# A change to a kernel

A Trainium2 kernel in Tile. Each change is traced through the code before it is run; then its result is given, and at the end why.

## The inputs

From the reference program:

~~~python
D_MODEL = 2048
BATCH = 1
SEQ = 256
DEPTH = 1
CHUNK = 64
D_MIX = D_MODEL
D_A = D_MIX // 2
D_B = D_MIX - D_A
GROUP_DIM = 64
N_GROUPS_A = D_A // GROUP_DIM
N_GROUPS_B = D_B // GROUP_DIM
CONV_A_WIDTH = 3
CONV_B_WIDTH = 31
D_IN = 3 * D_A + 2 * D_B
D_FF = 4 * D_MODEL
EPS = 1e-6
HEAD_DIM = 128
H_A = 4
H_B = 6
H_C = 6
N_HEADS = H_A + H_B + H_C
H_SOFT = H_B + H_C
MIX_WIDTH = N_HEADS * HEAD_DIM
N_BRANCH = 3
D_FF_2 = -(-(8 * D_MODEL) // (3 * 256)) * 256
Q_BLOCK = 128
MOBA_BLOCK = 256
MOBA_TOPK = 3
MOBA_Q_CHUNK = 32
DILATIONS = ((128, 1), (512, 4), (2048, 16))
BAND_BLOCK = 128
N_BUCKETS = 32
MAX_DISTANCE = 2048
RMS_EPS = 1e-6
NEG_INF = -1e30
_drawn_inputs = setup_inputs
def setup_inputs(seed=0):
    out = dict(first_inputs(seed))
    for name, value in second_inputs(seed + 1).items():
        if name != "x":
            out[name + "_2"] = value
    return out
def setup_inputs(seed=0):
    import zlib
    import numpy as np
    out = dict(_drawn_inputs(seed))
    spreads = {}
    factors = {'ln_b_gain': 5.358,
     'ln_b_bias': 6.458,
     'mix_post_gain': 3.519,
     'mlp_pre_gain': 4.043,
     'mlp_post_gain': 4.452,
     'g_mix_2': 8.0,
     'q_gain_2': 8.0,
     'k_gain_2': 8.0,
     'g_ffn_2': 6.31}
    for name, (base, spread) in spreads.items():
        noise = np.random.default_rng([zlib.crc32(name.encode()), seed]).standard_normal(out[name].shape)
        drawn = base * np.exp(spread * noise) if base else spread * noise
        out[name] = __import__('jax').numpy.asarray(drawn.astype(out[name].dtype))
    for name, factor in factors.items():
        out[name] = (out[name] * factor).astype(out[name].dtype)
    return out
~~~

## The kernel

This version passes the check below. Lines that stand in the diff are not repeated here, as marked.

~~~python
import math
import numpy as np
import concourse.bass as bass
import concourse.tile as tile
from concourse import mybir
from concourse.masks import make_identity
F32 = mybir.dt.float32
FR = mybir.dt.float32r
AF = mybir.ActivationFunctionType
ALU = mybir.AluOpType
AX = mybir.AxisListType
PSUM = bass.MemoryType.PSUM
P = 128
D = 2048
S = 256
NT = 2
C = 512
NC4 = 4
D_FF = 8192
D_FF2 = 5632
EPS = 1e-6
NEG = -1e30
SCALE = 128.0 ** -0.5
BVEC = 384
# ... lines 25 to 31 stand in the diff
    stp = tc.tile_pool(name="stp", bufs=N_STAGE)
    rp = tc.tile_pool(name="rp", bufs=N_RING)
    ap = tc.tile_pool(name="ap", bufs=N_A4)
    tp_ = tc.tile_pool(name="tp", bufs=2)
    sp = tc.tile_pool(name="sp", bufs=8)
    pa = tc.tile_pool(name="pa", bufs=4, space=PSUM)
# ... lines 38 to 44 stand in the diff
        return ap.tile(list(shape), dt, tag="a4", name=name)
    def t5(name, tag="t5", bufs=None, cols=C):
        return tmp.tile([P, cols], F32, tag=tag, name=name, **({"bufs": bufs} if bufs else {}))
    def sm(name, n=1):
        return sp.tile([P, 8], F32, tag="sm", name=name, bufs=24)[:, :n]
    def psa(name):
# ... lines 51 to 113 stand in the diff
                    base=0, channel_multiplier=1)
    past = cp.tile([P, 384], F32, name="past")
    G.memset(past, 1.0)
    G.affine_select(out=past[:, 0:256], in_=past[:, 0:256], pattern=[[1, 256]], compare_op=ALU.is_gt,
                    fill=0.0, base=0, channel_multiplier=-1)
    G.affine_select(out=past[:, 256:384], in_=past[:, 256:384], pattern=[[1, 128]], compare_op=ALU.is_gt,
                    fill=0.0, base=0, channel_multiplier=-1)
    relc = cp.tile([34, 12], F32, name="relc")
    nc.gpsimd.dma_start(relc[0:32, :], a["rel_bias_2"])
    nc.gpsimd.dma_start(relc[32:34, :], a["head_rows"])
# ... lines 124 to 139 stand in the diff
        rs = sm(f"rs_{name}", n)
        G.tensor_tensor(rs, ms, nhalf[:, :n], ALU.pow)
        return rs
    def total(cols, n, name):
        s = sm(f"tot_{name}")
        V.tensor_reduce(s, cols[:, :n], AX.X, ALU.add)
        return s
    def sumsq(src, acc, name):
        junk = t5(f"junk_{name}", tag="junk", bufs=1)
        A.activation(junk, src, AF.Square, accum_out=acc)
    def transp(src, name):
        ps = pst(f"tp_{name}")
        for i in range(4):
            T.transpose(ps[:, i * P:(i + 1) * P], src[:, i * P:(i + 1) * P], ident)
        return ps.rearrange("p (c t) -> p c t", c=4)
# ... lines 155 to 178 stand in the diff
                "(k p) c -> p k c", p=P))
# ... lines 180 to 195 stand in the diff
                for i in range(2):
# ... lines 197 to 203 stand in the diff
                ws = {g: load(g) for g in gs}
                for t in range(NT):
                    for g in gs:
# ... lines 207 to 213 stand in the diff
            t = a4(f"{name}_row{i}", shape=(P, 2, C))
            nc.gpsimd.dma_start(t, a[name][0, 1024 * i:1024 * (i + 1)].rearrange(
# ... lines 216 to 239 stand in the diff
            sg = t5(f"sg_{i}_{t}", tag="t5")
# ... lines 241 to 270 stand in the diff
            A.copy(cvT[i][:, :, t * P:(t + 1) * P], tps)
            if t == 1:
                acc = a4(f"ca{i}")
                ca[i] = acc
                for s in range(3):
                    for ct in range(4):
                        c8 = 4 * i + ct
                        wc = cT[:, C_CA + (2 - s) * 8 + c8:C_CA + (2 - s) * 8 + c8 + 1]
                        if s == 0:
                            V.tensor_scalar(acc[:, ct, :], cvT[i][:, ct, :], wc, None, ALU.mult)
# ... lines 281 to 410 stand in the diff
    acc = [a4(f"acc{n}", shape=(P, NT, C)) for n in range(NC4)]
    for p in range(1, 8):
        up(2 * p)
# ... lines 414 to 436 stand in the diff
            ss = sm(f"{nm}ss{i}{t}", 4)
            V.tensor_reduce(ss, sq.rearrange("p (h d) -> p h d", h=4), AX.X, ALU.add)
            rq = rstd(ss, 4, P, f"{nm}{i}{t}")
# ... lines 440 to 506 stand in the diff
            pr = t5(f"pr{i}{hh}", tag="s0", cols=384)
            st = sm(f"st{i}{hh}", 6)
            parts = ((slice(0, P), slice(P, S)), (slice(P, 384), slice(0, S)))
# ... lines 510 to 516 stand in the diff
            rd = sm(f"rd{i}{hh}", 2)
# ... lines 518 to 560 stand in the diff
                m = mg[n][:, t, :]
                if b == 0:
                    V.tensor_tensor(m, ps, gt[n, b][:, t, :], ALU.mult)
                else:
# ... lines 565 to 624 stand in the diff
        pair(2 * p)
        pair(2 * p + 1)
        down2(2 * p - 2, 2 * p)
# ... lines 628 to 633 stand in the diff
    df = np.maximum(d, 1).astype(f)
    large = 16 + (np.log(df / f(16)) / f(math.log(2048 / 16)) * f(16)).astype(np.int32)
    return np.where(d < 16, d, np.minimum(large, 31))
def _constants():
    d = 255 - np.arange(BVEC)
    b = _bucket(d)
    oh = np.zeros((34, BVEC), np.float32)
    ok = d >= 0
    oh[b[ok], np.nonzero(ok)[0]] = 1.0
    cnt = (d <= 128).astype(int) + (d % 4 == 0) + (d % 16 == 0)
    cnt = np.where(ok, cnt, 0)
    oh[32] = np.where(ok, 0.0, NEG)
    oh[33] = np.where(cnt > 0, np.log(np.maximum(cnt, 1)), NEG)
    rows = np.zeros((2, 12), np.float32)
    rows[0, :6] = 1.0
    rows[1, 6:] = 1.0
    return oh, rows
_INS = ['x', 'mix_pre_gain', 'w_in', 'conv_a_w', 'conv_b_w', 'conv_b_bias', 'ln_b_gain', 'ln_b_bias',
        'w_out', 'mix_post_gain', 'mlp_pre_gain', 'w_up', 'w_down', 'mlp_post_gain', 'g_mix_2', 'w_in_2',
        'q_gain_2', 'k_gain_2', 'w_branch_2', 'w_out_2', 'g_ffn_2', 'w_gu_2', 'w_down_2', 'rel_bias_2']
def kernel(**inputs):
    import concourse.bacc as bacc
    from concourse.bass_utils import run_bass_kernel_spmd
    nc = bacc.Bacc("TRN2", target_bir_lowering=False, num_devices=1)
    feed = {n: np.ascontiguousarray(inputs[n]) for n in _INS}
    feed["onehot"], feed["head_rows"] = _constants()
    arrays, aps = {}, {}
    for n, arr in feed.items():
        arrays[f"in_{n}_dram"] = arr
        aps[n] = nc.dram_tensor(f"in_{n}_dram", arr.shape, mybir.dt.from_np(arr.dtype), kind="ExternalInput").ap()
    aps["out"] = nc.dram_tensor("out_0_dram", (1, S, D), F32, kind="ExternalOutput").ap()
    with tile.TileContext(nc) as tc:
        tile_two_blocks(tc, aps)
    r = run_bass_kernel_spmd(nc, [arrays], core_ids=[0])
    return r.results[0]["out_0_dram"]
~~~

## The check

Each version is built for the chip and then run in the instruction-level simulator with its race detector on. The run must end, and the outputs must be finite and agree with the reference within bounds. A version can fail by a data race, a semaphore race, a deadlock, NaN or inf, wrong values, a read of memory that it has not written, or a refusal by the build. The simulator fills memory that was never written with NaN and refuses most reads of bytes that still belong to an earlier tile. Tile gives a tile its slot at its first write; tiles of one tag take their slots in the order in which the code first writes them, while other ready work may be reordered; a deadlock over slots is found when the kernel is built.

## Change 1, to the kernel above

~~~diff
--- before.py
+++ after.py
@@ -25,7 +25,10 @@
 N_RING = 7
 N_STAGE = 5
 N_A4 = 24
-BG_RATE = 1.0
+LAT = 3500.0
+CONV_PACE = 640.0
+POOL = (2, 5)
+EDGE = (1, 3, 5)
 def tile_two_blocks(tc, a):
     nc = tc.nc
     cp = tc.tile_pool(name="cp", bufs=1)
@@ -38,7 +41,8 @@
     pt = tc.tile_pool(name="pt", bufs=4, space=PSUM)
     dp = tc.tile_pool(name="dp", bufs=1, space=bass.MemoryType.DRAM)
     with cp as cp, stp as stp, rp as rp, ap as ap, tp_ as tp_, sp as sp, pa as pa, pt as pt, dp as dp:
-        _body(tc, nc, a, cp, stp, rp, ap, tp_, sp, pa, pt, dp)
+        with tc.manual_schedule(engines={mybir.EngineType.PE}):
+            _body(tc, nc, a, cp, stp, rp, ap, tp_, sp, pa, pt, dp)
 def _body(tc, nc, a, cp, stp, rp, ap, tmp, sp, pa, pt, dp):
     V, A, G, T = nc.vector, nc.scalar, nc.gpsimd, nc.tensor
     def a4(name, dt=F32, shape=(P, 4, S)):
@@ -51,63 +55,80 @@
         return pa.tile([P, C], F32, tag="acc", name=name)
     def pst(name):
         return pt.tile([P, C], F32, tag="pt", name=name)
-    queue = []
-    def bg(budget):
-        while queue and budget > 0:
+    clock = [0.0]
+    tasks = []
+    class Task:
+        def __init__(self, gen, delay=0.0):
+            self.gen, self.due, self.over = gen, clock[0] + delay, False
+        def step(self):
             try:
-                budget -= next(queue[0])
+                self.due = clock[0] + (next(self.gen) or 0.0)
             except StopIteration:
-                queue.pop(0)
-    def drain(gen=None):
-        while queue and (gen is None or gen in queue):
-            try:
-                next(queue[0])
-            except StopIteration:
-                queue.pop(0)
-    h = []
-    for n in range(NC4):
-        t = a4(f"x{n}", shape=(P, NT, C))
-        for tk in range(NT):
-            nc.scalar.dma_start(t[:, tk, :], a["x"][0, tk * P:(tk + 1) * P, n * C:(n + 1) * C])
-        h.append(t)
+                self.over = True
+    def spawn(gen, delay=0.0):
+        t = Task(gen, delay)
+        tasks.append(t)
+        if delay == 0:
+            run_due()
+        return t
+    def run_due():
+        for t in list(tasks):
+            while not t.over and t.due <= clock[0]:
+                t.step()
+        tasks[:] = [t for t in tasks if not t.over]
+    def advance(ns):
+        clock[0] += ns
+        run_due()
+    def need(cond):
+        while not cond():
+            live = [t for t in tasks if not t.over]
+            assert live
+            min(live, key=lambda t: t.due).step()
+        tasks[:] = [t for t in tasks if not t.over]
+    class Act:
+        def __init__(self, name):
+            self.name, self.tiles, self.done = name, None, set()
+        def part(self, tk):
+            if self.tiles is None:
+                self.tiles = (a4(f"{self.name}_hi", FR), a4(f"{self.name}_lo", FR))
+            sl = slice(tk * P, (tk + 1) * P)
+            return [x[:, :, sl] for x in self.tiles]
+        def full(self):
+            self.part(0)
+            return self.tiles
     ident = cp.tile([P, P], F32, name="ident")
     make_identity(nc, ident)
-    rows0 = tmp.tile([64, P], F32, tag="s0", name="rows0")
-    for i, nm in enumerate(("mix_pre_gain", "mlp_pre_gain", "g_mix_2", "g_ffn_2")):
+    gT = cp.tile([P, 64], F32, name="gT")
+    G_PRE, G_MLP, G_MIX2, G_FFN2 = 0, 16, 32, 48
+    C_BB, C_LG, C_LB, C_CA, C_QG, C_KG = 0, 8, 16, 24, 48, 60
+    rows_p = tmp.tile([16, P], F32, tag="s2", name="rows_p")
+    nc.scalar.dma_start(rows_p, a["mix_pre_gain"].rearrange("o (c p) -> (o c) p", p=P))
+    h = [a4(f"x{n}", shape=(P, NT, C)) for n in range(NC4)]
+    def load_x(n):
+        nc.sync.dma_start(h[n], a["x"][0, :, n * C:(n + 1) * C].rearrange("(t p) c -> p t c", p=P))
+    load_x(0)
+    nhalf = cp.tile([P, 8], F32, name="nhalf")
+    V.memset(nhalf, -0.5)
+    ps = pst("psg")
+    T.transpose(ps[:, :16], rows_p, ident[:16, :16])
+    V.tensor_copy(gT[:, 0:16], ps[:, :16])
+    rows0 = tmp.tile([48, P], F32, tag="s0", name="rows0")
+    for i, nm in enumerate(("mlp_pre_gain", "g_mix_2", "g_ffn_2")):
         nc.gpsimd.dma_start(rows0[16 * i:16 * i + 16, :], a[nm].rearrange("o (c p) -> (o c) p", p=P))
-    gT = cp.tile([P, 64], F32, name="gT")
-    ps = pst("psg0")
-    T.transpose(ps[:, :64], rows0, ident[:64, :64])
-    V.tensor_copy(gT, ps[:, :64])
-    G_PRE, G_MLP, G_MIX2, G_FFN2 = 0, 16, 32, 48
     rows1 = tmp.tile([72, P], F32, tag="s1", name="rows1")
-    r = 0
-    for nm in ("conv_b_bias", "ln_b_gain", "ln_b_bias"):
-        nc.gpsimd.dma_start(rows1[r:r + 8, :], a[nm].rearrange("o (c p) -> (o c) p", p=P))
-        r += 8
+    for i, nm in enumerate(("conv_b_bias", "ln_b_gain", "ln_b_bias")):
+        nc.gpsimd.dma_start(rows1[8 * i:8 * i + 8, :], a[nm].rearrange("o (c p) -> (o c) p", p=P))
     nc.gpsimd.dma_start(rows1[24:48, :], a["conv_a_w"].rearrange("o k (c p) -> (o k c) p", p=P))
     nc.gpsimd.dma_start(rows1[48:60, :], a["q_gain_2"][0])
     nc.gpsimd.dma_start(rows1[60:72, :], a["k_gain_2"][0])
-    cT = cp.tile([P, 72], F32, name="cT")
-    ps = pst("psg1")
-    T.transpose(ps[:, :72], rows1, ident[:72, :72])
-    V.tensor_copy(cT, ps[:, :72])
-    C_BB, C_LG, C_LB, C_CA, C_QG, C_KG = 0, 8, 16, 24, 48, 60
     rows2 = tmp.tile([124, 2, P], F32, tag="s2", name="rows2")
     cbw = a["conv_b_w"].rearrange("o k (c p) -> (o k c) p", p=P)
     for i in range(2):
         nc.gpsimd.dma_start(rows2[:, i, :], cbw[124 * i:124 * i + 124, :])
+    cT = cp.tile([P, 72], F32, name="cT")
     wbT = cp.tile([P, 248], F32, name="wbT")
-    ps = pst("psg2")
-    for i in range(2):
-        T.transpose(ps[:, 124 * i:124 * i + 124], rows2[:, i, :], ident[:124, :124])
-    V.tensor_copy(wbT, ps[:, :248])
     ones = cp.tile([P, P], F32, name="ones")
     G.memset(ones, 1.0)
-    eps_c = cp.tile([P, 4], F32, name="eps_c")
-    nhalf = cp.tile([P, 8], F32, name="nhalf")
-    G.memset(nhalf, -0.5)
-    G.memset(eps_c, EPS)
     stri = cp.tile([P, P], F32, name="stri")
     G.memset(stri, 1.0)
     G.affine_select(out=stri, in_=stri, pattern=[[-1, P]], compare_op=ALU.is_gt, fill=0.0,
@@ -124,16 +145,26 @@
     onehot = t5("onehot")
     nc.gpsimd.dma_start(onehot[0:34, :BVEC], a["onehot"])
     bias_dram = dp.tile([12, BVEC], F32, name="bias_dram")
-    ps = pst("psb")
-    T.matmul(ps[:12, :BVEC], relc, onehot[:34, :BVEC], start=True, stop=True)
-    bvec = t5("bvec", tag="t5b")
-    V.tensor_copy(bvec[:12, :BVEC], ps[:12, :BVEC])
-    nc.gpsimd.dma_start(bias_dram, bvec[:12, :BVEC])
-    skew = []
-    for i in range(12):
-        sk = dp.tile([P, BVEC], F32, name=f"skew{i}")
-        nc.gpsimd.dma_start(sk, bias_dram[i].partition_broadcast(P))
-        skew.append(sk)
+    skew = [dp.tile([P, BVEC], F32, name=f"skew{i}") for i in range(12)]
+    def constants():
+        ps = pst("psg0")
+        T.transpose(ps[:, :48], rows0, ident[:48, :48])
+        V.tensor_copy(gT[:, 16:64], ps[:, :48])
+        ps = pst("psg1")
+        T.transpose(ps[:, :72], rows1, ident[:72, :72])
+        V.tensor_copy(cT, ps[:, :72])
+        ps = pst("psg2")
+        for i in range(2):
+            T.transpose(ps[:, 124 * i:124 * i + 124], rows2[:, i, :], ident[:124, :124])
+        V.tensor_copy(wbT, ps[:, :248])
+        ps = pst("psb")
+        T.matmul(ps[:12, :BVEC], relc, onehot[:34, :BVEC], start=True, stop=True)
+        bvec = t5("bvec", tag="t5b")
+        V.tensor_copy(bvec[:12, :BVEC], ps[:12, :BVEC])
+        nc.gpsimd.dma_start(bias_dram, bvec[:12, :BVEC])
+        for i in range(12):
+            nc.gpsimd.dma_start(skew[i], bias_dram[i].partition_broadcast(P))
+        yield 0
     def rstd(ssq, n, width, name):
         ms = sm(f"ms_{name}", n)
         V.tensor_scalar(ms, ssq, 1.0 / width, EPS, ALU.mult, ALU.add)
@@ -155,24 +186,21 @@
     def split(src, hi, lo):
         A.copy(hi, src)
         V.tensor_tensor(lo, src, hi.bitcast(F32), ALU.subtract)
-    def gained(src, goff, n, tk, hi, lo, name):
+    def gained(src, goff, n, tk, act, name):
         tps = transp(src, name)
         m = tmp.tile([P, 4, P], F32, tag="gm", name=f"gm_{name}", bufs=2)
         g = gT[:, goff + 4 * n:goff + 4 * n + 4]
         V.tensor_tensor(m, tps, g.unsqueeze(2).to_broadcast([P, 4, P]), ALU.mult)
-        sl = slice(tk * P, (tk + 1) * P)
-        split(m, hi[:, :, sl], lo[:, :, sl])
-    def lhs(hi, lo):
-        return [(hi[i // 4][:, i % 4, :], lo[i // 4][:, i % 4, :]) for i in range(4 * len(hi))]
-    def hl(name):
-        return a4(f"{name}_hi", FR), a4(f"{name}_lo", FR)
+        split(m, *act.part(tk))
+        act.done.add(tk)
+    def lhs(acts):
+        return [(x, i) for x in acts for i in range(4)]
     jobs = [0]
-    def job(w, r0, c0, act, evac, stagger=False, rate=None):
+    def job(w, r0, c0, act, evac, stagger=False, pool=()):
         j = jobs[0]
         jobs[0] += 1
         K = len(act)
         pss = [psa(f"acc_{j}_{t}") for t in range(NT)]
-        ws = []
         def load(g):
             st = stp.tile([P, 2, C], F32, tag="st", name=f"st_{j}_{g}")
             nc.sync.dma_start(st, w[r0 + 2 * P * g:r0 + 2 * P * (g + 1), c0:c0 + C].rearrange(
@@ -180,16 +208,19 @@
             wh = rp.tile([P, 2, C], FR, tag="wh", name=f"wh_{j}_{g}")
             wl = rp.tile([P, 2, C], FR, tag="wl", name=f"wl_{j}_{g}")
             A.copy(wh, st)
-            V.tensor_tensor(wl, st, wh.bitcast(F32), ALU.subtract)
-            bg(rate if rate is not None else 1400)
+            (G if g in pool else V).tensor_tensor(wl, st, wh.bitcast(F32), ALU.subtract)
             return wh, wl
         def mm(t, k, wh, wl):
-            hi, lo = act[k]
+            x, c = act[k]
+            if t not in x.done:
+                need(lambda: t in x.done)
+            hi, lo = x.tiles
             sl = slice(t * P, (t + 1) * P)
             i = k % 2
-            T.matmul(pss[t], hi[:, sl], wh[:, i, :], start=(k == 0), stop=False)
-            T.matmul(pss[t], hi[:, sl], wl[:, i, :], start=False, stop=False)
-            T.matmul(pss[t], lo[:, sl], wh[:, i, :], start=False, stop=(k == K - 1))
+            T.matmul(pss[t], hi[:, c, sl], wh[:, i, :], start=(k == 0), stop=False)
+            T.matmul(pss[t], hi[:, c, sl], wl[:, i, :], start=False, stop=False)
+            T.matmul(pss[t], lo[:, c, sl], wh[:, i, :], start=False, stop=(k == K - 1))
+            advance(640.0)
         if not stagger:
             for g in range(K // 2):
                 wh, wl = load(g)
@@ -197,7 +228,7 @@
                     for t in range(NT):
                         mm(t, 2 * g + i, wh, wl)
             for t in range(NT):
-                evac(t, pss[t])
+                spawn(evac(t, pss[t]))
         else:
             for b0 in range(0, K // 2, 4):
                 gs = range(b0, min(b0 + 4, K // 2))
@@ -207,7 +238,7 @@
                         for i in range(2):
                             mm(t, 2 * g + i, *ws[g])
                     if gs[-1] == K // 2 - 1:
-                        evac(t, pss[t])
+                        spawn(evac(t, pss[t]))
     def gain_rows(name):
         out = []
         for i in range(2):
@@ -216,24 +247,38 @@
                 "(b c) -> b c", b=2).partition_broadcast(P))
             out.append(t)
         return [out[n // 2][:, n % 2, :] for n in range(NC4)]
-    xhl = [hl(f"xT{n}") for n in range(NC4)]
-    rs1 = []
-    for tk in range(NT):
-        ssq = sm(f"ssq_x{tk}", 4)
-        for n in range(NC4):
-            gained(h[n][:, tk, :], G_PRE, n, tk, *xhl[n], f"x{tk}{n}")
-            sumsq(h[n][:, tk, :], ssq[:, n:n + 1], f"x{tk}{n}")
-        rs1.append(rstd(total(ssq, 4, f"x{tk}"), 1, D, f"x{tk}"))
-    xact = lhs([t[0] for t in xhl], [t[1] for t in xhl])
+    xacts = [Act(f"xT{n}") for n in range(NC4)]
+    rs1 = [None, None]
+    def first(n):
+        if n > 0:
+            load_x(n)
+            yield 3000
+        for tk in range(NT):
+            gained(h[n][:, tk, :], G_PRE, n, tk, xacts[n], f"x{tk}{n}")
+    def stats():
+        for tk in range(NT):
+            ssq = sm(f"ssq_x{tk}", 4)
+            for n in range(NC4):
+                sumsq(h[n][:, tk, :], ssq[:, n:n + 1], f"x{tk}{n}")
+            rs1[tk] = rstd(total(ssq, 4, f"x{tk}"), 1, D, f"x{tk}")
+            yield 1500
+    for n in range(NC4):
+        tasks.append(Task(first(n), max(0.0, 5200.0 * (n - 1) + 100)))
+    tasks.append(Task(stats(), 15000.0))
+    tasks.append(Task(constants(), 19000.0))
+    xact = lhs(xacts)
     w_in = a["w_in"][0]
     keep = {}
     uT, cb, cvT, ca = {}, {}, {}, {}
-    yhl = {}
-    def ev_scaled(key, tag):
+    ya = [Act(f"ya{i}") for i in range(2)]
+    yb = [Act(f"yb{i}") for i in range(2)]
+    conv_ready = set()
+    def ev_scaled(key):
         def f(t, ps):
-            o = t5(f"{key}_{t}", tag=tag, bufs=2)
+            o = t5(f"{key}_{t}", tag="hold", bufs=2)
             A.activation(o, ps, AF.Copy, scale=rs1[t])
             keep[key, t] = o
+            yield 0
         return f
     def ev_gate(i):
         def f(t, ps):
@@ -241,30 +286,40 @@
             A.activation(sg, ps, AF.Sigmoid, scale=rs1[t])
             g = t5(f"g_{i}_{t}", tag="t5b")
             V.tensor_tensor(g, keep["val", t], sg, ALU.mult)
+            yield LAT
             tps = transp(g, f"g{i}{t}")
             if t == 0:
                 uT[i] = a4(f"uT{i}")
             A.copy(uT[i][:, :, t * P:(t + 1) * P], tps)
+            if t == 1:
+                conv_ready.add(i)
         return f
-    def conv_b(i):
-        u = uT[i]
-        acc = a4(f"cb{i}")
-        cb[i] = acc
-        for s in range(31):
-            for ct in range(4):
-                c8 = 4 * i + ct
-                wcol = wbT[:, (30 - s) * 8 + c8:(30 - s) * 8 + c8 + 1]
-                if s == 0:
-                    V.tensor_scalar(acc[:, ct, :], u[:, ct, :], wcol, cT[:, C_BB + c8:C_BB + c8 + 1],
-                                    ALU.mult, ALU.add)
-                else:
-                    V.scalar_tensor_tensor(acc[:, ct, s:], u[:, ct, :S - s], wcol, acc[:, ct, s:],
-                                           ALU.mult, ALU.add)
-                yield 400
+    def conv_b():
+        for i in range(2):
+            while i not in conv_ready:
+                yield 1500
+            u = [pst(f"u{i}{j}").rearrange("p (c t) -> p c t", c=2) for j in range(2)]
+            for j in range(2):
+                A.copy(u[j], uT[i][:, 2 * j:2 * j + 2, :])
+            acc = a4(f"cb{i}")
+            cb[i] = acc
+            for s in range(31):
+                for ct in range(4):
+                    c8 = 4 * i + ct
+                    wcol = wbT[:, (30 - s) * 8 + c8:(30 - s) * 8 + c8 + 1]
+                    if s == 0:
+                        V.tensor_scalar(acc[:, ct, :], u[ct // 2][:, ct % 2, :], wcol,
+                                        cT[:, C_BB + c8:C_BB + c8 + 1], ALU.mult, ALU.add)
+                    else:
+                        V.scalar_tensor_tensor(acc[:, ct, s:], u[ct // 2][:, ct % 2, :S - s], wcol,
+                                               acc[:, ct, s:], ALU.mult, ALU.add)
+                    yield CONV_PACE
+        yield from norm_b()
     def ev_v(i):
         def f(t, ps):
             cv = t5(f"cv_{i}_{t}", tag="t5")
             V.scalar_tensor_tensor(cv, ps, rs1[t], keep["c", t], ALU.mult, ALU.mult)
+            yield LAT
             tps = transp(cv, f"cv{i}{t}")
             if t == 0:
                 cvT[i] = a4(f"cvT{i}")
@@ -281,130 +336,135 @@
                         else:
                             V.scalar_tensor_tensor(acc[:, ct, s:], cvT[i][:, ct, :S - s], wc,
                                                    acc[:, ct, s:], ALU.mult, ALU.add)
+                    yield 2500
         return f
     def ev_b(i):
         def f(t, ps):
             b = t5(f"b_{i}_{t}", tag="t5")
             A.activation(b, ps, AF.Copy, scale=rs1[t])
+            yield LAT
             tps = transp(b, f"b{i}{t}")
-            sl = slice(t * P, (t + 1) * P)
             y = tmp.tile([P, 4, P], F32, tag="gm", name=f"ya_{i}_{t}", bufs=2)
-            V.tensor_tensor(y, tps, ca[i][:, :, sl], ALU.mult)
-            if t == 0:
-                yhl[i] = hl(f"ya{i}")
-            split(y, yhl[i][0][:, :, sl], yhl[i][1][:, :, sl])
+            V.tensor_tensor(y, tps, ca[i][:, :, t * P:(t + 1) * P], ALU.mult)
+            split(y, *ya[i].part(t))
+            ya[i].done.add(t)
         return f
-    for i in range(2):
-        job(w_in, 0, 3072 + C * i, xact, ev_scaled("val", "hold"))
-        job(w_in, 0, 4096 + C * i, xact, ev_gate(i))
-        queue.append(conv_b(i))
-    for i in range(2):
-        job(w_in, 0, 1024 + C * i, xact, ev_scaled("c", "hold"))
-        job(w_in, 0, 2048 + C * i, xact, ev_v(i))
-    for i in range(2):
-        job(w_in, 0, C * i, xact, ev_b(i))
+    def to_columns(cols, name):
+        ps = pst(name)
+        for t in range(NT):
+            dg = t5(f"dg_{name}{t}", tag="t5", cols=P)
+            V.tensor_scalar(dg, ident, cols[:, t:t + 1], None, ALU.mult)
+            T.matmul(ps[:, t * P:(t + 1) * P], ones, dg, start=True, stop=True)
+        return ps
+    def channel_sum(src, ps, i):
+        for t in range(NT):
+            for ct in range(4):
+                T.matmul(ps[:, t * 8 + 4 * i + ct:t * 8 + 4 * i + ct + 1], src[:, ct, t * P:(t + 1) * P],
+                         ones[:, 0:1], start=True, stop=True)
     def norm_b():
-        mu = pst("mu")
-        for c8 in range(8):
-            T.matmul(mu[:, :S], ones, cb[c8 // 4][:, c8 % 4, :], start=(c8 == 0), stop=(c8 == 7))
-        mus = t5("mus", tag="t5", cols=S)
-        A.activation(mus, mu[:, :S], AF.Copy, scale=1.0 / 1024)
-        yield 0
+        yield 1000
+        mp = pst("mu")
+        for i in range(2):
+            channel_sum(cb[i], mp, i)
+        mu = sm("mu", 2)
+        V.tensor_reduce(mu, mp[:, :16].rearrange("p (t c) -> p t c", t=2), AX.X, ALU.add)
+        V.tensor_scalar(mu, mu, 1.0 / 1024, None, ALU.mult)
+        yield 1000
+        mT = to_columns(mu, "muT")
+        for i in range(2):
+            V.tensor_tensor(cb[i], cb[i], mT[:, :S].unsqueeze(1).to_broadcast([P, 4, S]), ALU.subtract)
+        sq = []
+        for i in range(2):
+            sq.append(a4(f"sqb{i}"))
+            A.activation(sq[i], cb[i], AF.Square)
+        yield 4500
         var = pst("var")
         for i in range(2):
-            V.tensor_tensor(cb[i], cb[i], mus.unsqueeze(1).to_broadcast([P, 4, S]), ALU.subtract)
-            yield 1200
-        for i in range(2):
-            sq = a4(f"sqb{i}")
-            A.activation(sq, cb[i], AF.Square)
-            for t in range(NT):
-                for ct in range(4):
-                    T.matmul(var[:, t * 8 + 4 * i + ct:t * 8 + 4 * i + ct + 1], sq[:, ct, t * P:(t + 1) * P],
-                             ones[:, 0:1], start=True, stop=True)
-            yield 500
+            channel_sum(sq[i], var, i)
         vs = sm("vs", 2)
         V.tensor_reduce(vs, var[:, :16].rearrange("p (t c) -> p t c", t=2), AX.X, ALU.add)
         rs = rstd(vs, 2, 1024, "lnb")
-        rT = pst("rT")
-        for t in range(NT):
-            dg = t5(f"dg{t}", tag="t5", cols=P)
-            V.tensor_scalar(dg, ident, rs[:, t:t + 1], None, ALU.mult)
-            T.matmul(rT[:, t * P:(t + 1) * P], ones, dg, start=True, stop=True)
-        yield 500
-        rTs = t5("rTs", tag="t5", cols=S)
-        A.copy(rTs, rT[:, :S])
+        yield 2500
+        rT = to_columns(rs, "rT")
         for i in range(2):
-            V.tensor_tensor(cb[i], cb[i], rTs.unsqueeze(1).to_broadcast([P, 4, S]), ALU.mult)
-            yield 1200
-        for i in range(2):
+            V.tensor_tensor(cb[i], cb[i], rT[:, :S].unsqueeze(1).to_broadcast([P, 4, S]), ALU.mult)
             for ct in range(4):
                 c8 = 4 * i + ct
                 A.activation(cb[i][:, ct, :], cb[i][:, ct, :], AF.Silu, bias=cT[:, C_LB + c8:C_LB + c8 + 1],
                              scale=cT[:, C_LG + c8:C_LG + c8 + 1])
-            yhl[2 + i] = hl(f"yb{i}")
-            split(cb[i], *yhl[2 + i])
-            yield 1200
-    queue.append(norm_b())
+            split(cb[i], *yb[i].full())
+            yb[i].done.update((0, 1))
+            yield 2500
+    for i in range(2):
+        job(w_in, 0, 3072 + C * i, xact, ev_scaled("val"), pool=POOL if i else ())
+        job(w_in, 0, 4096 + C * i, xact, ev_gate(i), pool=POOL if i else ())
+        if i == 0:
+            spawn(conv_b())
+    for i in range(2):
+        job(w_in, 0, 1024 + C * i, xact, ev_scaled("c"), pool=POOL)
+        job(w_in, 0, 2048 + C * i, xact, ev_v(i), pool=POOL)
+    for i in range(2):
+        job(w_in, 0, C * i, xact, ev_b(i), pool=POOL)
     w_out = a["w_out"][0]
     grow = gain_rows("mix_post_gain")
     o = [a4(f"o{n}", shape=(P, NT, C)) for n in range(NC4)]
     for n in range(NC4):
         def ev(t, ps, n=n):
             A.copy(o[n][:, t, :], ps)
-        job(w_out, 0, C * n, lhs(*zip(yhl[0], yhl[1])), ev)
-    drain()
+            yield 0
+        job(w_out, 0, C * n, lhs(ya), ev, pool=POOL)
     def post_norm(acc, grows, goff, name):
-        nhl = [hl(f"{name}T{n}") for n in range(NC4)]
+        nact = [Act(f"{name}T{n}") for n in range(NC4)]
         rs_next = [None, None]
         ssq_o = [sm(f"ssqo_{name}{t}", 4) for t in range(NT)]
-        def finish(tk):
-            ro = rstd(total(ssq_o[tk], 4, f"o_{name}{tk}"), 1, D, f"o_{name}{tk}")
-            ssq = sm(f"ssq_{name}{tk}", 4)
-            for n in range(NC4):
-                u = t5(f"u_{name}{tk}{n}", tag="t5")
-                V.scalar_tensor_tensor(u, acc[n][:, tk, :], ro, grows[n], ALU.mult, ALU.mult)
-                V.tensor_tensor(h[n][:, tk, :], h[n][:, tk, :], u, ALU.add)
-                gained(h[n][:, tk, :], goff, n, tk, *nhl[n], f"{name}{tk}{n}")
-                sumsq(h[n][:, tk, :], ssq[:, n:n + 1], f"{name}{tk}{n}")
-            rs_next[tk] = rstd(total(ssq, 4, f"{name}{tk}"), 1, D, f"{name}{tk}")
         def ev(n):
             def f(t, ps):
-                V.tensor_tensor(acc[n][:, t, :], acc[n][:, t, :], ps, ALU.add)
-                sumsq(acc[n][:, t, :], ssq_o[t][:, n:n + 1], f"o_{name}{t}{n}")
-                if n == NC4 - 1:
-                    finish(t)
+                av = acc[n][:, t, :]
+                V.tensor_tensor(av, av, ps, ALU.add)
+                sumsq(av, ssq_o[t][:, n:n + 1], f"o_{name}{t}{n}")
+                if n < NC4 - 1:
+                    V.tensor_tensor(av, av, grows[n], ALU.mult)
+                    return
+                ro = rstd(total(ssq_o[t], 4, f"o_{name}{t}"), 1, D, f"o_{name}{t}")
+                ssq = sm(f"ssq_{name}{t}", 4)
+                for m in range(NC4):
+                    hv = h[m][:, t, :]
+                    if m == NC4 - 1:
+                        V.tensor_tensor(av, av, grows[n], ALU.mult)
+                    V.scalar_tensor_tensor(hv, acc[m][:, t, :], ro, hv, ALU.mult, ALU.add)
+                    yield 3500 if m == 0 else 1900
+                    gained(hv, goff, m, t, nact[m], f"{name}{t}{m}")
+                for m in range(NC4):
+                    sumsq(h[m][:, t, :], ssq[:, m:m + 1], f"{name}{t}{m}")
+                rs_next[t] = rstd(total(ssq, 4, f"{name}{t}"), 1, D, f"{name}{t}")
             return f
-        return nhl, rs_next, ev
-    nhl, rs2, ev = post_norm(o, grow, G_MLP, "m")
-    yb = lhs(*zip(yhl[2], yhl[3]))
+        return nact, rs_next, ev
+    mact, rs2, ev = post_norm(o, grow, G_MLP, "m")
     for n in range(NC4):
-        job(w_out, 1024, C * n, yb, ev(n), stagger=(n == NC4 - 1))
-    mact = lhs(*zip(*nhl))
+        job(w_out, 1024, C * n, lhs(yb), ev(n), stagger=(n == NC4 - 1))
+    mact = lhs(mact)
     w_up, w_down = a["w_up"][0], a["w_down"][0]
-    acc = None
-    grow = None
-    zhl = {}
+    zact = [Act(f"zT{f}") for f in range(16)]
     def up(f):
         def ev(t, ps):
             rl = t5(f"rl{f}_{t}", tag="t5")
             A.activation(rl, ps, AF.Relu, scale=rs2[t])
             z = t5(f"z{f}_{t}", tag="t5b")
             A.activation(z, rl, AF.Square)
+            yield LAT
             tps = transp(z, f"z{f}{t}")
-            if t == 0:
-                zhl[f] = hl(f"zT{f}")
-            sl = slice(t * P, (t + 1) * P)
-            split(tps, zhl[f][0][:, :, sl], zhl[f][1][:, :, sl])
-        job(w_up, 0, C * f, mact, ev, stagger=(f == 0))
+            split(tps, *zact[f].part(t))
+            zact[f].done.add(t)
+        job(w_up, 0, C * f, mact, ev, stagger=(f == 0), pool=EDGE if f == 0 else ())
     def down(p, ev_last=None):
-        act = lhs(*zip(zhl[2 * p], zhl[2 * p + 1]))
         for n in range(NC4):
             def ev(t, ps, n=n):
                 if p == 0:
                     A.copy(acc[n][:, t, :], ps)
                 else:
                     V.tensor_tensor(acc[n][:, t, :], acc[n][:, t, :], ps, ALU.add)
-            job(w_down, 1024 * p, C * n, act, ev_last(n) if ev_last else ev,
+                yield 0
+            job(w_down, 1024 * p, C * n, lhs(zact[2 * p:2 * p + 2]), ev_last(n) if ev_last else ev,
                 stagger=(ev_last is not None and n == NC4 - 1))
     up(0)
     up(1)
@@ -414,23 +474,28 @@
         up(2 * p + 1)
         down(p - 1)
     grow = gain_rows("mlp_post_gain")
-    nhl, rs3, ev = post_norm(acc, grow, G_MIX2, "p")
+    hact, rs3, ev = post_norm(acc, grow, G_MIX2, "p")
     down(7, ev)
-    hact = lhs(*zip(*nhl))
+    hact = lhs(hact)
     h_dram = dp.tile([P, NC4, NT, C], F32, name="h_dram")
-    for n in range(NC4):
-        nc.gpsimd.dma_start(h_dram[:, n], h[n])
+    def spill():
+        for n in range(NC4):
+            nc.gpsimd.dma_start(h_dram[:, n], h[n])
+        yield 0
     w_in2 = a["w_in_2"][0]
-    qT, kT, vv, ohl = {}, {}, {}, {}
+    qT, kT, vv = {}, {}, {}
+    oact = [Act(f"oT{i}") for i in range(4)]
+    heads_done = [0] * 4
     def ev_qk(store, i, goff, nm):
         def f(t, ps):
             raw = t5(f"{nm}{i}_{t}", tag="t5")
             A.activation(raw, ps, AF.Copy, scale=rs3[t])
-            if t == 0:
-                store[i] = a4(f"{nm}T{i}")
-            dst = store[i][:, :, t * P:(t + 1) * P]
             if i == 0:
-                A.copy(dst, transp(raw, f"{nm}{i}{t}"))
+                yield LAT
+                tps = transp(raw, f"{nm}{i}{t}")
+                if t == 0:
+                    store[i] = a4(f"{nm}T{i}")
+                A.copy(store[i][:, :, t * P:(t + 1) * P], tps)
                 return
             sq = t5(f"{nm}sq{i}_{t}", tag="t5b")
             A.activation(sq, raw, AF.Square)
@@ -440,67 +505,73 @@
             qn = t5(f"{nm}n{i}_{t}", tag="t5b")
             V.tensor_tensor(qn.rearrange("p (h d) -> p h d", h=4), raw.rearrange("p (h d) -> p h d", h=4),
                             rq.unsqueeze(2).to_broadcast([P, 4, P]), ALU.mult)
+            yield 2 * LAT
             tps = transp(qn, f"{nm}{i}{t}")
+            if t == 0:
+                store[i] = a4(f"{nm}T{i}")
             g = cT[:, goff + 4 * (i - 1):goff + 4 * i]
-            V.tensor_tensor(dst, tps, g.unsqueeze(2).to_broadcast([P, 4, P]), ALU.mult)
+            V.tensor_tensor(store[i][:, :, t * P:(t + 1) * P], tps, g.unsqueeze(2).to_broadcast([P, 4, P]),
+                            ALU.mult)
         return f
     def ev_v2(i):
         def f(t, ps):
             if t == 0:
                 vv[i] = a4(f"v{i}", shape=(P, NT, C))
             A.activation(vv[i][:, t, :], ps, AF.Copy, scale=rs3[t])
+            if t == 1:
+                att = stick if i == 0 else soft
+                tasks.append(Task(att(i, (0, 1)), 1000.0))
+                tasks.append(Task(att(i, (2, 3)), 3500.0))
+            yield 0
         return f
-    def finish_head(i, hh, ops_, lo_slice=None):
-        split(ops_, ohl[i][0][:, hh, :], ohl[i][1][:, hh, :])
     def pv(i, hh, pT, ops_):
         v = vv[i]
         hs = slice(hh * P, (hh + 1) * P)
         T.matmul(ops_[:, 0:S], v[:, 0, hs], pT[:, 0:S], start=True, stop=False)
         T.matmul(ops_[:, P:S], v[:, 1, hs], pT[:, S:S + P], start=False, stop=True)
-    def stick(i):
-        ohl[i] = hl(f"oT{i}")
-        for hh in range(4):
+        hi, lo = oact[i].full()
+        split(ops_[:, :S], hi[:, hh, :], lo[:, hh, :])
+        heads_done[i] += 1
+        if heads_done[i] == 4:
+            oact[i].done.update((0, 1))
+    def stick(i, heads):
+        for hh in heads:
             q, k = qT[i][:, hh, :], kT[i][:, hh, :]
             zp = pst(f"z_s{hh}")
             T.matmul(zp[:, 0:S], k[:, 0:P], q, start=True, stop=True)
             T.matmul(zp[:, S:384], k[:, P:S], q[:, P:S], start=True, stop=True)
             z = t5(f"zs{hh}", tag="s2", cols=384)
             A.activation(z, zp[:, :384], AF.Copy, scale=SCALE)
-            yield 0
             e = t5(f"e{hh}", tag="s1", cols=384)
             V.scalar_tensor_tensor(e, z, -1.0, z, ALU.mult, ALU.min)
             A.activation(e, e, AF.Exp)
             A.activation(e, e, AF.Ln, bias=1.0)
-            yield 700
             lb = t5(f"lb{hh}", tag="s0", cols=384)
             V.scalar_tensor_tensor(lb, z, 0.0, e, ALU.min, ALU.subtract)
-            yield 700
             l1 = t5(f"l1{hh}", tag="s1", cols=384)
             V.tensor_tensor(l1, lb, z, ALU.subtract)
             V.tensor_tensor(l1, l1, past, ALU.mult)
-            yield 1000
+            yield 7000
             af = pst(f"af{hh}")
             T.matmul(af[:, 0:S], stri, l1[:, 0:S], start=True, stop=False)
             T.matmul(af[:, P:S], ones, l1[:, S:384], start=False, stop=True)
             T.matmul(af[:, S:384], stri, l1[:, S:384], start=True, stop=True)
-            yield 0
             V.tensor_tensor(lb, lb, af[:, :384], ALU.add)
             w = t5(f"w{hh}", tag="s2", cols=384)
             A.activation(w, lb, AF.Exp)
             V.tensor_tensor(w, w, past, ALU.mult)
-            yield 1000
+            yield 5000
             op = pst(f"op_s{hh}")
             pv(i, hh, w, op)
-            finish_head(i, hh, op[:, :S])
-            yield 700
-    def soft(i):
-        ohl[i] = hl(f"oT{i}")
-        for hh in range(4):
+            yield 1500
+    def soft(i, heads):
+        for hh in heads:
             head = 4 * i + hh - 4
             q, k = qT[i][:, hh, :], kT[i][:, hh, :]
             tb = t5(f"tb{i}{hh}", tag="tb", cols=S)
             nc.gpsimd.dma_start(tb, bass.AP(tensor=skew[head].tensor, offset=skew[head].offset + 127,
                                             ap=[[BVEC - 1, P], [1, S]]))
+            yield 2500
             lp = pst(f"lp{i}{hh}")
             T.matmul(lp[:, 0:P], q[:, 0:P], k[:, 0:P], start=True, stop=True)
             T.matmul(lp[:, P:384], q[:, P:S], k, start=True, stop=True)
@@ -510,7 +581,6 @@
             for t, (cs, bs) in enumerate(parts):
                 V.scalar_tensor_tensor(pr[:, cs], lp[:, cs], SCALE, tb[:, bs], ALU.mult, ALU.add)
                 V.tensor_reduce(st[:, t:t + 1], pr[:, cs], AX.X, ALU.max)
-                yield 900
             V.tensor_scalar(st[:, 2:4], st[:, 0:2], -1.0, None, ALU.mult)
             for t, (cs, bs) in enumerate(parts):
                 A.activation(pr[:, cs], pr[:, cs], AF.Exp, bias=st[:, 2 + t:3 + t], accum_out=st[:, 4 + t:5 + t])
@@ -518,43 +588,43 @@
             V.reciprocal(rd, st[:, 4:6])
             for t, (cs, bs) in enumerate(parts):
                 V.tensor_scalar(pr[:, cs], pr[:, cs], rd[:, t:t + 1], None, ALU.mult)
-            yield 700
+            yield 6500
             pp = pst(f"pp{i}{hh}")
             T.transpose(pp[:, 0:P], pr[:, 0:P], ident)
             T.transpose(pp[:, P:S], pr[:, P:S], ident)
             T.transpose(pp[:, S:384], pr[:, S:384], ident)
             pT = t5(f"pT{i}{hh}", tag="s1", cols=384)
             A.copy(pT, pp[:, :384])
-            yield 0
+            yield LAT
             op = pst(f"op{i}{hh}")
             pv(i, hh, pT, op)
-            finish_head(i, hh, op[:, :S])
-            yield 700
+            yield 0
     for i in range(4):
-        job(w_in2, 0, C * i, hact, ev_qk(qT, i, C_QG, "q"), stagger=(i == 0))
+        job(w_in2, 0, C * i, hact, ev_qk(qT, i, C_QG, "q"), stagger=(i == 0), pool=EDGE if i == 0 else ())
+        if i == 0:
+            spawn(spill())
         job(w_in2, 0, 2048 + C * i, hact, ev_qk(kT, i, C_KG, "k"))
         job(w_in2, 0, 4096 + C * i, hact, ev_v2(i))
-        queue.append(stick(i) if i == 0 else soft(i))
     w_br, w_out2 = a["w_branch_2"][0], a["w_out_2"][0]
-    mhl = {}
-    gt = {}
+    mgact = [Act(f"mT{n}") for n in range(NC4)]
+    gt, mg = {}, {}
     def gates(n):
         for b in range(3):
-            gt[n, b] = a4(f"gate{n}{b}", shape=(P, NT, C))
             def ev(t, ps, b=b):
+                if t == 0:
+                    gt[n, b] = a4(f"gate{n}{b}", shape=(P, NT, C))
                 A.activation(gt[n, b][:, t, :], ps, AF.Sigmoid, scale=rs3[t])
+                yield 0
             job(w_in2, 0, 6144 + 2048 * b + C * n, hact, ev)
-    mg = {}
+    def merge_out(n, t):
+        tps = transp(mg[n][:, t, :], f"mg{n}{t}")
+        split(tps, *mgact[n].part(t))
+        mgact[n].done.add(t)
     def fin(n):
         for t in range(NT):
-            tps = transp(mg[n][:, t, :], f"mg{n}{t}")
-            if t == 0:
-                mhl[n] = hl(f"mT{n}")
-            sl = slice(t * P, (t + 1) * P)
-            split(tps, mhl[n][0][:, :, sl], mhl[n][1][:, :, sl])
-            yield 700
+            merge_out(n, t)
+            yield 2500
     def branches(n):
-        oact = lhs(*zip(*[ohl[i] for i in range(4)]))
         mg[n] = a4(f"mg{n}", shape=(P, NT, C))
         for b, (k0, k1) in enumerate(((0, 4), (4, 10), (10, 16))):
             def ev(t, ps, b=b):
@@ -565,60 +635,59 @@
                     u = t5(f"mu{n}{t}{b}", tag="t5")
                     V.tensor_tensor(u, ps, gt[n, b][:, t, :], ALU.mult)
                     V.tensor_tensor(m, m, u, ALU.add)
-            job(w_br, P * k0, C * n, oact[k0:k1], ev, stagger=(n == 3 and b == 2))
+                if n == 3 and b == 2:
+                    yield LAT
+                    merge_out(n, t)
+                yield 0
+            job(w_br, P * k0, C * n, lhs(oact)[k0:k1], ev, stagger=(n == 3 and b == 2))
     for n in range(NC4):
         gates(n)
-        if n == 0:
-            drain()
         if n == 3:
-            queue.extend(fin(i) for i in range(3))
+            for i in range(3):
+                tasks.append(Task(fin(i), 1000.0 + 5000.0 * i))
         branches(n)
-    queue.append(fin(3))
-    drain()
-    h3 = []
+    h3 = [a4(f"h3_{n}", shape=(P, NT, C)) for n in range(NC4)]
     for n in range(NC4):
-        t = a4(f"h3_{n}", shape=(P, NT, C))
-        nc.gpsimd.dma_start(t, h_dram[:, n])
-        h3.append(t)
-    mgact = lhs(*zip(*[mhl[n] for n in range(4)]))
-    fhl = [hl(f"fT{n}") for n in range(NC4)]
+        nc.gpsimd.dma_start(h3[n], h_dram[:, n])
+    facts = [Act(f"fT{n}") for n in range(NC4)]
     ssq4 = [sm(f"ssq4{t}", 4) for t in range(NT)]
     rs4 = [None, None]
     for n in range(NC4):
         def ev(t, ps, n=n):
             hv = h3[n][:, t, :]
             V.tensor_tensor(hv, hv, ps, ALU.add)
-            gained(hv, G_FFN2, n, t, *fhl[n], f"f{t}{n}")
+            yield 1500 if n == 3 else LAT
+            gained(hv, G_FFN2, n, t, facts[n], f"f{t}{n}")
             sumsq(hv, ssq4[t][:, n:n + 1], f"f{t}{n}")
             if n == 3:
                 rs4[t] = rstd(total(ssq4[t], 4, f"f{t}"), 1, D, f"f{t}")
-        job(w_out2, 0, C * n, mgact, ev, stagger=(n in (0, 3)))
-    fact = lhs(*zip(*fhl))
+        job(w_out2, 0, C * n, lhs(mgact), ev, stagger=(n in (0, 3)))
+    fact = lhs(facts)
     w_gu, w_down2 = a["w_gu_2"][0], a["w_down_2"][0]
-    ahl = {}
+    aact = [Act(f"aT{f}") for f in range(11)]
     sgs = {}
     def pair(f):
         def ev_g(t, ps):
             sgs[t] = t5(f"sg2_{f}_{t}", tag="hold", bufs=2)
             A.activation(sgs[t], ps, AF.Silu, scale=rs4[t])
+            yield 0
         def ev_u(t, ps):
             u = t5(f"uu{f}_{t}", tag="t5")
             V.scalar_tensor_tensor(u, ps, rs4[t], sgs[t], ALU.mult, ALU.mult)
+            yield LAT
             tps = transp(u, f"uu{f}{t}")
-            if t == 0:
-                ahl[f] = hl(f"aT{f}")
-            sl = slice(t * P, (t + 1) * P)
-            split(tps, ahl[f][0][:, :, sl], ahl[f][1][:, :, sl])
+            split(tps, *aact[f].part(t))
+            aact[f].done.add(t)
         job(w_gu, 0, C * f, fact, ev_g, stagger=(f == 0))
         job(w_gu, 0, D_FF2 + C * f, fact, ev_u)
     def down2(f0, f1, last=False):
-        act = lhs(*zip(*[ahl[f] for f in range(f0, f1)]))
         for n in range(NC4):
             def ev(t, ps, n=n):
                 V.tensor_tensor(h3[n][:, t, :], h3[n][:, t, :], ps, ALU.add)
                 if last:
                     nc.sync.dma_start(a["out"][0, t * P:(t + 1) * P, n * C:(n + 1) * C], h3[n][:, t, :])
-            job(w_down2, C * f0, C * n, act, ev, stagger=(last and n == 3))
+                yield 0
+            job(w_down2, C * f0, C * n, lhs(aact[f0:f1]), ev, stagger=(last and n == 3))
     pair(0)
     pair(1)
     for p in range(1, 5):
@@ -628,6 +697,7 @@
     pair(10)
     down2(8, 10)
     down2(10, 11, last=True)
+    need(lambda: all(t.over for t in tasks))
 def _bucket(d):
     f = np.float32
     d = np.maximum(d, 0)
~~~

### Trace

1. Hunks in order.
 - Constants: `LAT`, `CONV_PACE`, `POOL`, `EDGE` replace `BG_RATE`.
 - `_body` runs inside `tc.manual_schedule(engines={PE})`.
 - The queue becomes a virtual clock with tasks (`spawn`, `run_due`, `advance`, `need`) and an `Act` class over the tag `a4`.
 - Setup: x loads on sync, `rows_p` in tag `s2`, `constants()` deferred.
 - `job`: `wl` partly on GpSimd, `advance(640.0)` per `mm`, evacuations spawned.
 - First block: `ev_gate`, `ev_v`, `ev_b` hold a temp across `yield LAT`; `conv_b` reads `u` from two `pt` banks; `norm_b` is rewritten with `channel_sum` and `to_columns` (tag `t5`).
 - `post_norm`, `up`, `down`: deferred transposes, in-place gain product.
 - Second block: attention split into two tasks per group, deferred `gt`, `merge_out`, `fin`.
 - Tail: `need(all over)`.

2. Opening. Job 0 needs `xacts[0]`; `first(0)` has due 100 and `need` steps the least due. `first(1)` runs at clock 640, loads, and resumes at 3840, before k=4 at 5120. `first(3)` starts at 10880 and resumes at or after 13880, before k=12 at 15360. `stats` runs from 15360, after all four loads are emitted, and again near 17000; `rs1` exists before the first evacuation at 20480. `constants` runs at 19200 and writes `cT`, `wbT` and `gT[:,16:64]` before any reader. This closes.

3. GpSimd operands: `G.tensor_tensor(wl, st, wh.bitcast(F32), ALU.subtract)` touches SBUF only, which the GpSimd rule allows. `V.scalar_tensor_tensor(acc..., u..., wcol, acc...)` has one PSUM tensor input. `V.tensor_tensor(cb[i], cb[i], mT...)` also has one. ScalarE writes `u` as fp32, a 4-byte dtype. All legal.

4. PSUM banks: `pa` 4 plus `pt` 4 is 8. `u` keeps 2 of the `pt` banks during a conv; the other two serve transposes. The conv's DVE ops depend on no later PE instruction, so `u10` and `u11` can always get banks. `channel_sum` issues one-column matmuls with `start=True` into one bank. The Trainium skill's PSUM page says such a start clears bits, not data, and each column is a complete sum; columns 0-15 are all written. The values stand.

5. `a4` slots, 24. MLP at its widest: h 4, `mact` 8, `acc` 4, z 8 makes 24, and `down` finishes a pair before the next pair's tiles. Merge: `hact` 8, `oact` 8, `gt` 3, `mg` 4 makes 23, with `fin` after the last `hact` read. These fit.

6. Are values held across yields safe in small tags? `hold`: `keep[...]` is read in the first step of the next evacuation, which closes that. `t5b`: `ev_gate` keeps two `g`, with no other writer for 3500. `ev_qk`: `qn0` held, `sq1` freed by its reduce, then `qn1`; two slots suffice. The stick tasks keep one `l1`, one `lb` or one `w` each, two tasks, two slots.

7. Tag `t5` remains. It comes from `tp_ = tc.tile_pool(name="tp", bufs=2)`, and `t5(..., tag="t5")` passes no `bufs`, so 2 slots. `ev_b` writes `b = t5(f"b_{i}_{t}", tag="t5")`, then `yield LAT`, then `transp(b, ...)`. Both t=0 and t=1 are spawned back to back in a non-stagger job, so both slots are taken for 3500. Does another `t5` writer land in that window, with PE work ahead of those transposes? `to_columns` is a candidate: `dg = t5(..., tag="t5", cols=P)` followed by `T.matmul(..., ones, dg, ...)`.

8. Clock by hand. A `w_in` job has K=16, 2 t: 32 × 640 = 20480. Ends: gate0 40960, gate1 81920, v1 163840, b0 184320, b1 204800. `need` never moves the clock.

9. `conv_b` is spawned at 40960 and polls: due 42460, stepped at 42880; due 44380, stepped at 44800. The two `ev_gate(0)` tasks have due 44460, are stepped at 44800, and stand earlier in `tasks`, so `conv_ready` has 0 when `conv_b` looks. First conv op at 44800. Each group has 31 × 4 = 124 yields of 640, one per `mm`. Group 0 ends at 44800 + 79360 = 124160; group 1 is ready (gate1 at 81920 plus LAT) and ends at 203520.

10. At 203520 `norm_b` begins with `yield 1000`, due 204520, stepped at 204800 by the `advance` of job b1's last `mm`. It emits the `mu` sums and yields 1000: due 205800. Control returns to job b1, which spawns `ev_b(1)` for t=0 and t=1 at 204800: `b_1_0` and `b_1_1` written in `t5`, due 208300. The `w_out` job then begins: `ya[0]` is already done, clock 205440, then 206080. There `norm_b` is stepped and emits `to_columns(mu, "muT")`: tile `dg_muT0`, then its matmul. The transposes of `b_1_0` and `b_1_1` are emitted only at 208640. The `need` on `ya[1]` comes at k=4, clock 209920, too late to pull them forward.

11. Dependencies: `dg_muT0` is the third live `t5` tile, and its first write must wait for a release of `b_1_0` or `b_1_1`. Each release needs its PE transposes. Under `manual_schedule` for PE, as named, PE takes its instructions in traced order, so `T.matmul(ones, dg)` stands before those transposes and waits for `dg`. Could an older `t5` tile be the one that frees? `b_0_*` freed theirs near 188000, and those two slots are what `b_1_*` now hold. Could PE reorder? The Trainium skill's TensorE page says only LDWEIGHTS is pulled ahead, and slot waiting is settled at build in any case. The cycle is closed: dg → slot → transpose → PE order → matmul → dg.

12. Remaining places. Second `to_columns`: near 214000, after the `ya` transposes, with no holder of `t5`; harmless. `post_norm`: `av` gets `grows[3]` once, and `hv = acc*ro + hv` matches the former form. `rs_next[t]` and `rs4[t]` are set in the same step as the last `done.add`. Spill follows the last write of `h`, since job q0 required all of `hact`. Nothing further is found.

13. Weighing: step 11's cycle follows from exact integers of the clock and a two-slot tag, and no schedule that keeps the traced PE order escapes it. No earlier fault precedes it. The doubt left is how strictly the manual order binds PE. The forecast is a deadlock over slots, found at the build.

Verdict before the run: it deadlocks (chance of passing: 12 in 100).

### Result

The version deadlocked.

~~~text
DeadlockException: Deadlock detected!
Tile tb11_9604 (needed by I-9605, InstDMACopy from kernel.py::572) is waiting for a slot of tag 'tb' of pool 'tp' (bufs=2); all of that tag's slots are held by tb10_9456, tb12_9492.
Tile dg_muT0_2191 (needed by I-2192, InstTensorScalarPtr from kernel.py::356) is waiting for a slot of tag 't5' of pool 'tp' (bufs=2); all of that tag's slots are held by b_1_0_2164, b_1_1_2166.
Tile wh_11_3_2391 (needed by I-2393, InstTensorCopy from kernel.py::210) is waiting for a slot of tag 'wh' of pool 'rp' (bufs=7); all of that tag's slots are held by wh_10_0_2180, wh_10_1_2211, wh_10_2_2249, wh_10_3_2290, wh_11_0_2328, wh_11_1_2355, wh_11_2_2373.
Tile st_13_0_2487 (needed by I-2488, InstDMACopy from kernel.py::206) is waiting for a slot of tag 'st' of pool 'stp' (bufs=5); all of that tag's slots are held by st_11_3_2389, st_12_0_2411, st_12_1_2429, st_12_2_2447, st_12_3_2465.
If the tiles on a line above must be live at the same time, raise bufs= for their tag or give some of them another tag.
  line 735, in kernel: with tile.TileContext(nc) as tc:
~~~

## Trying a fix

Step 11 found this cycle. The message's second line is its core: dg_muT0_2191 (356) waits for tag t5, whose two slots b_1_0_2164 and b_1_1_2166 hold. The tb, wh and st lines follow from the stopped PE order. Moving dg to s0, idle between constants() and attention, parts the two.

~~~diff
--- before.py
+++ after.py
@@ -353,5 +353,5 @@
         ps = pst(name)
         for t in range(NT):
-            dg = t5(f"dg_{name}{t}", tag="t5", cols=P)
+            dg = t5(f"dg_{name}{t}", tag="s0", cols=P)
             V.tensor_scalar(dg, ident, cols[:, t:t + 1], None, ALU.mult)
             T.matmul(ps[:, t * P:(t + 1) * P], ones, dg, start=True, stop=True)
~~~

Both dg tiles of muT then find s0 free: rows0 is last read in constants() at 19200, and lb and pr come only in the second block. The rT pair follows once the muT matmuls are traced. P columns fit the 384-column slots, so SBUF does not grow. No other printed t5 or t5b holder meets a foreign writer within its delay. The doubt left is a second fault behind this one, in the a4 counts or values. Chance of passing: 82 in 100.

The patched version passed the check.

The run confirms that moving `dg` off tag `t5` removes the deadlock and that no second fault stops the check; the patched version was not run on a chip. The patch cures the fault for the check. It keeps the delayed evacuations and the manual PE order, and the printed lines show no overlap given up. Moving `b` in `ev_b` off tag `t5` is another place to mend.

## Why change 1 failed

The deciding rule comes from the code together with the message: `tc.manual_schedule(engines={mybir.EngineType.PE})` leaves PE in traced order, so a matmul whose operand tile waits for a slot also holds back the later-traced transpose that would release one.

Before the change, `ev_b` traced its transpose in the same call as the write of `b`, with no `yield` between them, so no `dg` matmul could be traced between the two.

On a chip. The build stops while the instructions are being ordered, so no program exists and nothing reaches a chip.

The trace in hindsight. Steps 7 to 11 decided it and reached the real cause. Recounted, 44800, 124160, 203520, 206080 and 208640 all hold.

Step 2 is false in "`first(0)` has due 100": `max(0.0, 5200.0 * (0 - 1) + 100)` is 0.0, and 100 is the due of `first(1)`. Its later times stand.

Step 11 took the strict PE order from the name `manual_schedule`; the result settles that doubt. The trace named no second fault, and the pass of the patched version showed none.

To carry over. When evacuations are delayed and PE is held to traced order, list for each pool tag the tiles live across a yield. Where they can hold every slot of the tag, check that no further tile of that tag feeds a PE instruction traced before every PE instruction that would release one of those slots.
